# A change to a kernel

A Trainium2 kernel in Tile. Each change is traced through the code before it is run; then its result is given, and at the end why.

## The inputs

From the reference program:

~~~python
D_MODEL = 1024
BATCH = 1
SEQ = 512
DEPTH = 1
N_META = 16
GDN_HEADS = 8
GDN_DK = 128
GDN_DV = 128
CONV_WIDTH = 4
CHUNK = 64
ATT_HEADS = 8
ATT_KV_HEADS = 2
ATT_HD = 128
ATT_GROUP = ATT_HEADS // ATT_KV_HEADS
IDX_HEADS = 8
IDX_HD = 64
TOPK_MAX = 256
Q_BLOCK = 128
ROPE_THETA = 10000.0
D_FF = 4 * D_MODEL
EPS = 1e-6
GDN_QK_W = GDN_HEADS * GDN_DK
GDN_V_W = GDN_HEADS * GDN_DV
ATT_Q_W = ATT_HEADS * ATT_HD
ATT_KV_W = ATT_KV_HEADS * ATT_HD
SPLITS = (GDN_QK_W, GDN_QK_W, GDN_V_W, GDN_V_W, GDN_HEADS, GDN_HEADS,
          ATT_Q_W, ATT_KV_W, ATT_KV_W, IDX_HEADS * IDX_HD, IDX_HD, IDX_HEADS,
          D_MODEL, D_MODEL)
N_IN = sum(SPLITS)
kernel_name = "hybrid_gdn_dsa_gated_block"
_drawn_inputs = setup_inputs
def setup_inputs(seed: int = 0) -> dict:
    key = jax.random.key(seed)
    ks = jax.random.split(key, 20)
    f32 = jnp.float32
    def nrm(k, shape, scale):
        return jax.random.normal(k, shape, f32) * scale
    def gain(k, shape):
        return 1.0 + 0.02 * jax.random.normal(k, shape, f32)
    dt = jnp.exp(jax.random.uniform(ks[5], (DEPTH, GDN_HEADS), f32, math.log(1e-3), math.log(1e-1)))
    return {
        "x": jax.random.normal(ks[0], (BATCH, SEQ, D_MODEL), f32),
        "meta_tokens": nrm(ks[1], (N_META, D_MODEL), 1.0),
        "pre_mix_norm": gain(ks[2], (DEPTH, D_MODEL)),
        "w_in": nrm(ks[3], (DEPTH, D_MODEL, N_IN), D_MODEL ** -0.5),
        "conv_w": nrm(ks[4], (DEPTH, CONV_WIDTH, 2 * GDN_QK_W + GDN_V_W), CONV_WIDTH ** -0.5),
        "a_log": jnp.log(jax.random.uniform(ks[6], (DEPTH, GDN_HEADS), f32, 1.0, 16.0)),
        "dt_bias": jnp.log(jnp.expm1(dt)),
        "gdn_norm": gain(ks[7], (DEPTH, GDN_DV)),
        "w_branch_gdn": nrm(ks[8], (DEPTH, GDN_V_W, D_MODEL), GDN_V_W ** -0.5),
        "w_branch_dsa": nrm(ks[9], (DEPTH, ATT_Q_W, D_MODEL), ATT_Q_W ** -0.5),
        "w_out": nrm(ks[10], (DEPTH, D_MODEL, D_MODEL), D_MODEL ** -0.5),
        "post_mix_norm": gain(ks[11], (DEPTH, D_MODEL)),
        "pre_mlp_norm": gain(ks[12], (DEPTH, D_MODEL)),
        "w_up": nrm(ks[13], (DEPTH, D_MODEL, D_FF), D_MODEL ** -0.5),
        "w_down": nrm(ks[14], (DEPTH, D_FF, D_MODEL), D_FF ** -0.5),
        "post_mlp_norm": gain(ks[15], (DEPTH, D_MODEL)),
    }
def setup_inputs(seed=0):
    import zlib
    import numpy as np
    out = dict(_drawn_inputs(seed))
    spreads = {}
    factors = {'gdn_norm': 3.797, 'post_mix_norm': 3.79, 'pre_mlp_norm': 13.824, 'post_mlp_norm': 17.705}
    for name, (base, spread) in spreads.items():
        noise = np.random.default_rng([zlib.crc32(name.encode()), seed]).standard_normal(out[name].shape)
        drawn = base * np.exp(spread * noise) if base else spread * noise
        out[name] = __import__('jax').numpy.asarray(drawn.astype(out[name].dtype))
    for name, factor in factors.items():
        out[name] = (out[name] * factor).astype(out[name].dtype)
    return out
~~~

## The kernel

This version passes the check below. Parts that the changes do not touch are left out, as marked.

~~~python
import math
from contextlib import ExitStack
import numpy as np
import concourse.bass as bass
import concourse.tile as tile
from concourse import mybir
from concourse._compat import with_exitstack
F32 = mybir.dt.float32
F32R = mybir.dt.float32r
I32 = mybir.dt.int32
AF = mybir.ActivationFunctionType
ALU = mybir.AluOpType
AX = mybir.AxisListType
PSUM = bass.MemoryType.PSUM
DRAM = bass.MemoryType.DRAM
P = 128
D = 1024
KT = D // P
NM = 16
L = 512
T = NM + L
HT = T // 2
NH = 8
NT = L // P
DFF = 4096
EPS = 1e-6
BIG = 1e30
TOPK = 128
IDX_H = 8
IDX_D = 64
S4 = {"a": 4 * T, "b": 4 * L}
@with_exitstack
def hybrid_block(ctx: ExitStack, tc: tile.TileContext, io: dict, dbg=None):
    nc = tc.nc
    V, S, G, TE = nc.vector, nc.scalar, nc.gpsimd, nc.tensor
    def pool(name, bufs=1, stack=ctx, **kw):
        return stack.enter_context(tc.tile_pool(name=name, bufs=bufs, **kw))
    def f(ap):
        return ap.bitcast(F32)
    cst = pool("cst")
    wp = pool("wp")
    wk = pool("wk")
# ... lines 43 to 49 left out
    def ptile(name, p=None):
        return (p or pp).tile([P, 512], F32, tag="ps", name=name)
    def stile(name):
        return ptile(name, sp)
    def const(name, shape, dt=F32, tag=None):
        return cst.tile(shape, dt, tag=tag or name, name=name)
    ident = const("ident", [P, P])
    G.memset(ident, 0.0)
    G.affine_select(ident, ident, pattern=[[-1, P]], compare_op=ALU.not_equal, fill=1.0, base=0, channel_multiplier=1)
    tri1 = wk.tile([P, 2, P], F32, tag="tb", name="tri1", bufs=2)
    tri, ones = tri1[:, 0, :], tri1[:, 1, :]
    one = const("one", [P, 1])
    G.memset(one, 1.0)
    G.memset(ones, 1.0)
    G.affine_select(tri, ones, pattern=[[1, P]], compare_op=ALU.is_ge, fill=0.0, base=0, channel_multiplier=-1)
    gT = const("gT", [P, KT])
    nc.sync.dma_start(gT, io["preT"])
# ... lines 67 to 72 left out
    def wload(src, n, name):
        raw = wp.tile([P, 1024], F32, tag="raw", name=f"raw_{name}", bufs=2)
        nc.sync.dma_start(raw[:, :n], src)
        hi = wp.tile([P, 1024], F32R, tag="hl", name=f"hi_{name}", bufs=5)
        lo = wp.tile([P, 1024], F32R, tag="hl", name=f"lo_{name}", bufs=5)
        S.copy(hi[:, :n], raw[:, :n])
        V.tensor_tensor(lo[:, :n], raw[:, :n], f(hi[:, :n]), ALU.subtract)
        return hi, lo
    def rsqrt(out, a, shape, tag):
        p, n = shape
        y, t, h = (wk.tile([P, 40], F32, tag=f"rs_{x}", name=f"{x}_{tag}")[:p, :n] for x in "yth")
# ... lines 84 to 86 left out
        for it in range(3):
            if n == 1:
                V.scalar_tensor_tensor(t, y, y, h, ALU.mult, ALU.mult)
            else:
                V.tensor_tensor(t, y, y, ALU.mult)
                V.tensor_tensor(t, t, h, ALU.mult)
            V.scalar_tensor_tensor(out if it == 2 else y, t, 1.5, y, ALU.add, ALU.mult)
    def negabs(out, a):
        V.tensor_scalar(out.bitcast(I32), a.bitcast(I32), -(2**31), None, ALU.bitwise_or)
    def tokcols(t):
        return (0, NM) if t == 0 else (NM + (t - 1) * P, P)
    nhi = npool.tile([P, KT, T], F32R, name="nhi")
    nlo = npool.tile([P, KT, T], F32R, name="nlo")
    rb = const("rb", [P, T])
    sqs = wk.tile([P, T], F32, tag="ca", name="sqs", bufs=2)
    xr_ = slots.tile([P, KT, T], F32, tag="s1", name="xr")
    for k in range(KT):
# ... lines 104 to 107 left out
        sq = sqs if k == 0 else wk.tile([P, T], F32, tag="ca", name=f"xsq{k}", bufs=2)
        S.activation(sq, xr, AF.Square)
        S.activation(nhi[:, k, :], xr, AF.Copy, scale=gT[:, k : k + 1])
        V.scalar_tensor_tensor(nlo[:, k, :], xr, gT[:, k : k + 1], f(nhi[:, k, :]), ALU.mult, ALU.subtract)
        if k:
            V.tensor_tensor(sqs, sqs, sq, ALU.add)
    def token_scales():
        ssn = stile("ssn")
        rn_a = const("rn_a", [P, 5])
        rn = const("rn", [P, 5])
        V.memset(rn_a, 1.0)
        for t in range(5):
            c, n = tokcols(t)
            TE.matmul(ssn[:n, t : t + 1], sqs[:, c : c + n], one, start=True, stop=True)
        V.tensor_scalar(rn_a[:, 1:5], ssn[:, 1:5], 1.0 / D, EPS, ALU.mult, ALU.add)
        V.tensor_scalar(rn_a[:NM, 0:1], ssn[:NM, 0:1], 1.0 / D, EPS, ALU.mult, ALU.add)
        rsqrt(rn, rn_a, (P, 5), "n")
        def rows():
            pb, pc = stile("pb"), stile("pc")
            for t in range(5):
                c, n = tokcols(t)
                dg = wk.tile([P, P], F32, tag="cb", name=f"dg{t}", bufs=2)
                V.tensor_scalar(dg[:n, :n], ident[:n, :n], rn[:n, t : t + 1], None, ALU.mult)
                if t:
                    TE.matmul(pb[:, c - NM : c - NM + n], ones, dg, start=True, stop=True)
                else:
                    TE.matmul(pc[:, :n], ones[:n, :], dg[:n, :n], start=True, stop=True)
            S.copy(rb[:, :NM], pc[:, :NM])
            S.copy(rb[:, NM:], pb)
        return rn, rows
    def proj_a(w, name, moving=None, m=P, full=True):
        hi, lo = w
        mh, ml, base = moving if moving is not None else (nhi, nlo, 0 if full else NM)
        parts = [(ptile(f"pa_{name}_{i}"), c, HT) for i, c in enumerate((0, HT))] if full else [(ptile(f"pa_{name}"), 0, L)]
        for pt, c, n in parts:
            for k in range(KT):
                ws, ms = slice(k * m, (k + 1) * m), slice(base + c, base + c + n)
                TE.matmul(pt[:m, :n], hi[:, ws], mh[:, k, ms], start=(k == 0), stop=False)
                TE.matmul(pt[:m, :n], hi[:, ws], ml[:, k, ms], start=False, stop=False)
                TE.matmul(pt[:m, :n], lo[:, ws], mh[:, k, ms], start=False, stop=(k == KT - 1))
        return parts
    misc = const("misc", [96, T])
    G.memset(misc[64:96, :], 0.0)
    for pt, c, n in proj_a(w_misc, "misc", m=88):
        S.copy(misc[:88, c : c + n], pt[:88, :n])
    scp = stile("scp")
    for t in range(1, 5):
        c, n = tokcols(t)
# ... lines 156 to 164 left out
    def small(name, n=5):
        return const(name, [P, n, NH])
# ... lines 167 to 184 left out
    V.scalar_tensor_tensor(gg, gg, -1.0, ea.rearrange("p (o h) -> p o h", o=1).to_broadcast([P, 5, NH]), ALU.mult, ALU.mult)
    gcp = stile("gcp")
    g4 = gg[:, 1:5, :].rearrange("p a b -> p (a b)")
    TE.matmul(gcp[:, 8:40], tri, g4, start=True, stop=True)
    TE.matmul(gcp[:NM, 0:8], tri[:NM, :NM], gg[:NM, 0, :], start=True, stop=True)
    TE.matmul(gcp[:, 48:80], ones, g4, start=True, stop=True)
    TE.matmul(gcp[:NM, 40:48], ones[:NM, :NM], gg[:NM, 0, :], start=True, stop=True)
    gc, gl = small("gc"), small("gl")
    for dst, o in ((gc, 0), (gl, 40)):
# ... lines 194 to 196 left out
    egc, egl, kts = small("egc"), small("egl"), small("kts")
    S.activation(egc, gc, AF.Exp)
    S.activation(egl, gl, AF.Exp)
    V.tensor_tensor(kts, gl, gc, ALU.subtract)
    S.activation(kts, kts, AF.Exp)
    gtp = stile("gtp")
    TE.transpose(gtp[:32, 0:P], gc[:, 1:5, :].rearrange("p a b -> p (a b)"), ident)
    TE.transpose(gtp[:NH, P : P + NM], gc[:NM, 0, :], ident[:NM, :NM])
    gts = wk.tile([32, P + NM], F32, tag="cb", name="gts", bufs=2)
    V.tensor_copy(gts[:, 0:P], gtp[:32, 0:P])
    V.tensor_copy(gts[:NH, P : P + NM], gtp[:NH, P : P + NM])
    gcd = dr.tile([32, P], F32, name="gcd")
    gcdm = dr.tile([NH, NM], F32, name="gcdm")
    G.dma_start(gcd, gts[:, 0:P])
    G.dma_start(gcdm, gts[:NH, P : P + NM])
    egts = wk.tile([P, T], F32, tag="cb", name="egts", bufs=2)[:32, :P]
    last_exp = S.activation(egts, gts[:, 0:P], AF.Exp)
    egcd = dr.tile([32, P], F32, name="egcd")
    E = slots.tile([P, 32, P], F32, tag="s2", name="E")
    for h in range(NH):
        G.dma_start(E[:, 4 * h : 4 * h + 4, :], gcd.rearrange("(o j h) c -> h o j c", o=1, h=NH)[h].broadcast_to([P, NT, P]))
    G.dma_start(egcd, egts)
    zsp = cst.tile([P, 1024], F32, tag="st", name="zsp", bufs=2)[:NM]
    Em, Lmm = (zsp[:, o : o + P].rearrange("p (h s) -> p h s", s=NM) for o in (768, 896))
    G.dma_start(Em, gcdm.rearrange("(o a) b -> o a b", o=1).broadcast_to([NM, NH, NM]))
    ngc = small("ngc")
    V.tensor_scalar(ngc, gc, -1.0, None, ALU.mult)
    for h in range(NH):
        S.activation(Em[:, h, :], Em[:, h, :], AF.Abs, bias=ngc[:NM, 0, h : h + 1])
    def decay_abs(h):
        for i in range(4 * h, 4 * h + 4):
            S.activation(E[:, i, :], E[:, i, :], AF.Abs, bias=ngc[:, 1 + i % 4, h : h + 1])
    if dbg:
        dbg("misc", misc[:88]); dbg("gc", gc); dbg("beta", beta)
    silu = []
    def conv(g, c0, parts_of, out, name):
        cv = wk.tile([P, T], F32, tag="cv", name=f"cv_{name}", bufs=2)
        for pt, c, n in parts_of:
            S.copy(cv[:, c : c + n], pt[:, :n])
        V.tensor_tensor(cv, cv, rb, ALU.mult)
        y = wk.tile([P, T], F32, tag="y", name=f"cy_{name}", bufs=2)[:, : T - c0]
        S.activation(y, cv[:, c0:], AF.Copy, scale=convw[:, g, 3:4])
        for s in range(1, 4):
            o = max(c0, s)
            V.scalar_tensor_tensor(y[:, o - c0 :], cv[:, o - s : T - s], convw[:, g, 3 - s : 4 - s], y[:, o - c0 :], ALU.mult, ALU.add)
        with tc.issue_after(last_exp.ins):
            silu.append(S.activation(y if out is None else out, y, AF.Silu))
        return y
    kT = slots.tile([P, NH, T], F32, tag="s1", name="kT")
    ssk = const("ssk", [P, 2, 5, 4])
    G.memset(ssk[:, :, 0, :], 1.0)
    rk = const("rk", [P, 2, 5, 4])
    a1, a2, a3 = (small(x) for x in ("a1", "a2", "a3"))
    LD = 4 * (32 * P + 32)
    ld = [dr.tile([16, LD], F32, name=f"ld{x}") for x in range(2)]
    lam = slots.tile([P, 4096], F32, tag="s6", name="lam")
    lhs = slots.tile([P, 32, P], F32, tag="s3", name="lhs")
    lt = lam[:, 0:1024].rearrange("p (r s) -> p r s", s=32)
    XL = lam[:, 1024:3072].rearrange("p (i c) -> p i c", c=64)
    L1 = lam[:, 3072:4096].rearrange("p (i c) -> p i c", c=32)
    def keys(h):
        w = wload(io["w_k"][h], 1024, f"k{h}")
        sq = conv(8 + h, 0, proj_a(w, f"k{h}"), kT[:, h, :], f"k{h}")
        S.activation(sq, kT[:, h, :], AF.Square)
        ps = stile(f"kss{h}")
        for t in range(5):
            c, n = tokcols(t)
            TE.matmul(ps[:n, t : t + 1], sq[:, c : c + n], one, start=True, stop=True)
        x = h // 4
        S.copy(ssk[:, x, 1:5, h % 4], ps[:, 1:5])
        S.copy(ssk[:NM, x, 0, h % 4 : h % 4 + 1], ps[:NM, 0:1])
    def products(x):
        nonlocal last_exp
        h0 = 4 * x
        with tc.issue_after(silu[-1].ins):
            for h in range(h0, h0 + 4):
                e = E[:, 4 * h : 4 * h + 4, :]
                last_exp = S.activation(e, e, AF.Exp, scale=-1.0)
            if x == 0:
                last_exp = S.activation(Em, Em, AF.Exp, scale=-1.0)
        hh = slice(h0, h0 + 4)
        V.tensor_scalar(ssk[:, x], ssk[:, x], EPS, None, ALU.add)
        rsqrt(rk[:, x].rearrange("p a b -> p (a b)"), ssk[:, x].rearrange("p a b -> p (a b)"), (P, 20), f"k{x}")
        V.tensor_tensor(a2[:, :, hh], rk[:, x], beta[:, :, hh], ALU.mult)
        V.tensor_tensor(a1[:, :, hh], a2[:, :, hh], rk[:, x], ALU.mult)
        V.scalar_tensor_tensor(a3[:, :, hh], a1[:, :, hh], -1.0, egc[:, :, hh], ALU.mult, ALU.mult)
        for h in range(h0, h0 + 4):
            gp = stile(f"gp{h}")
            for j in range(NT):
                kt = kT[:, h, NM + j * P : NM + (j + 1) * P]
                TE.matmul(gp[:, j * P : (j + 1) * P], kt, kt, start=True, stop=True)
            for j in range(NT):
                V.scalar_tensor_tensor(lhs[:, 4 * h + j, :], gp[:, j * P : (j + 1) * P], a1[:, 1 + j, h : h + 1], E[:, 4 * h + j, :], ALU.mult, ALU.mult)
        ii = slice(16 * x, 16 * x + 16)
        G.dma_start(ld[x][:, : P * P].rearrange("i (c s) -> c i s", s=P), lhs[:, ii, :])
        for b in range(4):
            q = slice(64 * x + 16 * b, 64 * x + 16 * b + 16)
            G.dma_start(lt[q], ld[x].rearrange("i (b q) -> b i q", b=4)[b][:, : 32 * P].rearrange("i (r c) -> i r c", c=P)[:, :, 0:32])
        for q in range(2):
            r1, r2 = slice(64 * q, 64 * q + 32), slice(64 * q + 32, 64 * q + 64)
            G.tensor_copy(L1[r2, ii, :], lhs[r2, ii, r1])
        G.tensor_copy(XL[64:128, ii, :], lhs[64:128, ii, 0:64])
    for h in range(NH):
        keys(h)
        if h > 3:
            decay_abs(2 * h - 8)
            decay_abs(2 * h - 7)
        if h == 5:
            products(0)
    products(1)
    gpm = stile("gpm")
    for h in range(NH):
        TE.matmul(gpm[:NM, h * NM : (h + 1) * NM], kT[:, h, 0:NM], kT[:, h, 0:NM], start=True, stop=True)
    for h in range(NH):
        V.scalar_tensor_tensor(Lmm[:, h, :], gpm[:NM, h * NM : (h + 1) * NM], a1[:NM, 0, h : h + 1], Em[:, h, :], ALU.mult, ALU.mult)
    G.affine_select(E, E, pattern=[[0, 32], [1, P]], compare_op=ALU.is_ge, fill=0.0, base=0, channel_multiplier=-1)
    xd = dr.tile([2, 4, 16, 32, 32], F32, name="xd")
    yd = dr.tile([2, 4, 16, 32, 32], F32, name="yd")
    lm_ = dr.tile([NH, NM, NM], F32, name="lm_")
    ym_ = dr.tile([NH, NM, NM], F32, name="ym_")
    G.dma_start(lm_.rearrange("h r s -> r h s"), Lmm)
    def substitute(nlane, n, lt, x, tmp):
        G.memset(x, 0.0)
        G.memset(x.rearrange("p a b -> p (a b)")[:, 0 : n * n : n + 1], 1.0)
        for s in range(n - 1):
            a, b = n - 1 - s, s + 1
            tv = tmp[:, : a * b].rearrange("p (a b) -> p a b", b=b)
            V.tensor_tensor(tv, lt[:, s + 1 :, s : s + 1].to_broadcast([nlane, a, b]), x[:, s : s + 1, :b].to_broadcast([nlane, a, b]), ALU.mult)
            V.tensor_tensor(x[:, s + 1 :, :b], x[:, s + 1 :, :b], tv, ALU.subtract)
            yield
        V.tensor_copy(tmp.rearrange("p (a b) -> p a b", b=n), x.rearrange("p a b -> p b a"))
    Ym = const("Ym", [NM, NH, NM])
    Y = [slots.tile([P, S4[x]], F32, tag=f"s4{x}", name=f"Y{x}")[:, :2048].rearrange("p (i c) -> p i c", c=P) for x in "ab"]
    def inverse():
        lx, ltmp = (wk.tile([P, 1024], F32, tag="tb", name=f"sub{x}", bufs=2) for x in range(2))
        xl = lx.rearrange("p (a b) -> p a b", b=32)
        for x in range(2):
            G.memset(Y[x], 0.0)
        G.memset(XL[0:32, :, 32:64], 0.0)
        yield from substitute(P, 32, lt, xl, ltmp)
        for x in range(2):
            lanes = slice(64 * x, 64 * x + 64)
            G.dma_start(yd[x].rearrange("b i r s -> (b i) (r s)"), ltmp[lanes])
            G.dma_start(xd[x].rearrange("b i r s -> (b i) (r s)"), lx[lanes])
        for x in range(2):
            ii = slice(16 * x, 16 * x + 16)
            for b in range(4):
                r = slice(32 * b, 32 * b + 32)
                G.dma_start(Y[x][r, :, r], yd[x, b].rearrange("i s c -> s i c"))
                if b < 3:
                    G.dma_start((XL[r, ii, r] if b < 2 else L1[r, ii]), xd[x, b].rearrange("i r s -> r i s"))
        yield
        zl, zx = (zsp[:NH, o : o + 256].rearrange("p (a b) -> p a b", b=NM) for o in (0, 256))
        G.dma_start(zl, lm_)
        zt = zsp[:NH, 512:768]
        yield from substitute(NH, NM, zl, zx, zt)
        G.dma_start(ym_.rearrange("h s c -> h (s c)"), zt)
        G.dma_start(Ym, ym_.rearrange("h s c -> s h c"))
    inv = inverse()
    def advance(n):
        for _ in range(n):
            next(inv, None)
    vb = slots.tile([P, 32, P], F32, tag="s5", name="vb")
    vbm = cst.tile([NM, NH, P], F32, tag="st", name="vbm", bufs=2)
    for h in range(NH):
        w = wload(io["w_v"][h], 1024, f"v{h}")
        vT = conv(16 + h, 0, proj_a(w, f"v{h}"), None, f"v{h}")
        advance(3)
        ps, pm = stile(f"vtp{h}"), stile(f"vtm{h}")
        for j in range(NT):
            TE.transpose(ps[:, j * P : (j + 1) * P], vT[:, NM + j * P : NM + (j + 1) * P], ident)
        TE.transpose(pm[:NM, 0:P], vT[:, 0:NM], ident)
        for j in range(NT):
            S.mul(vb[:, 4 * h + j, :], ps[:, j * P : (j + 1) * P], a2[:, 1 + j, h : h + 1])
        S.mul(vbm[:, h, :], pm[:NM, 0:P], a2[:NM, 0, h : h + 1])
    qT = slots.tile([P, NH, L], F32, tag="s3", name="qT")
    ssq = const("ssq", [P, NT, NH])
    for h in range(NH):
        w = wload(io["w_q"][h], 1024, f"q{h}")
        q = qT[:, h, :]
        sq = conv(h, NM, proj_a(w, f"q{h}"), q, f"q{h}")
        S.activation(sq, q, AF.Square)
        ps = stile(f"qss{h}")
        for j in range(NT):
            TE.matmul(ps[:, j : j + 1], sq[:, j * P : (j + 1) * P], one, start=True, stop=True)
        S.copy(ssq[:, :, h], ps[:, 0:NT])
        pa = stile(f"qk{h}")
        for j in range(NT):
            c = j * P
            TE.matmul(pa[:, c : c + P], kT[:, h, NM + c : NM + c + P], q[:, c : c + P], start=True, stop=True)
        e = E[:, 4 * h : 4 * h + 4, :]
        V.tensor_tensor(e, pa.rearrange("p (j c) -> p j c", c=P), e, ALU.mult)
        ex = wk.tile([P, L], F32, tag="cc", name=f"qex{h}", bufs=2)
        G.dma_start(ex.rearrange("p (j c) -> p j c", c=P), egcd.rearrange("(o j h) c -> h o j c", o=1, h=NH)[h].broadcast_to([P, NT, P]))
        V.tensor_tensor(q, q, ex, ALU.mult)
        advance(4)
    rq, rqq = small("rq", NT), small("rqq", NT)
    advance(60)
    V.tensor_scalar(ssq, ssq, EPS, None, ALU.add)
    rsqrt(rq.rearrange("p a b -> p (a b)"), ssq.rearrange("p a b -> p (a b)"), (P, 32), "q")
    V.tensor_scalar(rq, rq, float(P) ** -0.5, None, ALU.mult)
    V.scalar_tensor_tensor(rqq, rq, 1.0 / P, rq, ALU.mult, ALU.mult)
    Mt = wk.tile([P, 1024], F32, tag="tb", name="Mt", bufs=2)
    for half in range(2):
        pm, py = stile(f"pm{half}"), stile(f"py{half}")
        for q in range(2):
            r1, r2 = slice(64 * q, 64 * q + 32), slice(64 * q + 32, 64 * q + 64)
            for i in range(16):
                e = half * 16 + i
                TE.matmul(pm[r1, 32 * i : 32 * i + 32], L1[r2, e, :], Y[half][r2, i, r2], start=True, stop=True)
        for q in range(2):
            r1 = slice(64 * q, 64 * q + 32)
            S.copy(Mt[r1, half * 512 : half * 512 + 512], pm[r1, :])
        for q in range(2):
            r1 = slice(64 * q, 64 * q + 32)
            for i in range(16):
                e = half * 16 + i
                TE.matmul(py[r1, 32 * i : 32 * i + 32], (L1 if q else XL)[r1, e, 0:32], Mt[r1, 32 * e : 32 * e + 32], start=True, stop=True)
        for q in range(2):
            r1, r2 = slice(64 * q, 64 * q + 32), slice(64 * q + 32, 64 * q + 64)
            S.mul(Y[half][r1, :, r2], py[r1, :].rearrange("p (a b) -> p a b", b=32), -1.0)
        V.transpose(XL[32:64, half * 16 : half * 16 + 16, 0:32], Y[half][0:32, :, 32:64])
    for qd in range(4):
        pm, py = stile(f"pm2{qd}"), stile(f"py2{qd}")
        M2 = wk.tile([64, 512], F32, tag="tb", name=f"M2{qd}", bufs=2)
        for i in range(8):
            e = qd * 8 + i
            TE.matmul(pm[:64, 64 * i : 64 * i + 64], XL[64:128, e, :], Y[e // 16][64:128, e % 16, 64:128], start=True, stop=True)
        S.copy(M2[:, :512], pm[:64, :])
        for i in range(8):
            e = qd * 8 + i
            TE.matmul(py[:64, 64 * i : 64 * i + 64], XL[0:64, e, :], M2[:, 64 * i : 64 * i + 64], start=True, stop=True)
        S.mul(Y[qd // 2][0:64, qd % 2 * 8 : qd % 2 * 8 + 8, 64:128], py[:64, :].rearrange("p (a b) -> p a b", b=64), -1.0)
    if dbg:
        pass
    def proj_b(src, name, lhs, evac, tiles=range(NT)):
        ws = [wload(src[c], 1024, f"{name}{c}") for c in range(2)]
        for t in tiles:
            pt = ptile(f"pb_{name}{t}")[:, :256]
            for k in range(KT):
                lh, ll = lhs(k, t)
                whi, wlo = (a[:, (k % 4) * 256 : (k % 4) * 256 + 256] for a in ws[k // 4])
                TE.matmul(pt, lh, whi, start=(k == 0), stop=False)
                TE.matmul(pt, lh, wlo, start=False, stop=False)
                TE.matmul(pt, ll, whi, start=False, stop=(k == KT - 1))
            evac(pt, t)
    gnh = const("gnh", [P, P])
    G.dma_start(gnh, io["gdn_norm"].broadcast_to([P, P]))
    zn = slots.tile([P, NT, D], F32, tag="s6", name="zn")
    for hf in range(4):
        def z_evac(pt, t, hf=hf):
            zg = wk.tile([P, T], F32, tag="y", name=f"zg{hf}{t}", bufs=2)[:, :256]
            S.activation(zg, pt, AF.Silu, scale=rn[:, 1 + t : 2 + t])
            V.tensor_tensor(
                zn[:, t, hf * 256 : hf * 256 + 256].rearrange("p (a b) -> p a b", b=P), zg.rearrange("p (a b) -> p a b", b=P),
                gnh.rearrange("p (o b) -> p o b", o=1).to_broadcast([P, 2, P]), ALU.mult,
            )
        proj_b(io["w_z"][hf], f"z{hf}", lambda k, t: (nhi[:, k, NM + t * P : NM + (t + 1) * P], nlo[:, k, NM + t * P : NM + (t + 1) * P]), z_evac)
    def ktok(cols, n, col, h0, name):
        ps = stile(f"ktp{name}")
        for i in range(4):
            TE.transpose(ps[:n, i * P : (i + 1) * P], kT[:, h0 + i, cols], ident)
        kt = wk.tile([P, 512], F32, tag="cc", name=f"kt{name}", bufs=2)[:n].rearrange("p (a b) -> p a b", b=P)
        V.tensor_tensor(kt, ps[:n].rearrange("p (a b) -> p a b", b=P), kts[:n, col, h0 : h0 + 4].rearrange("p (a o) -> p a o", o=1).to_broadcast([n, 4, P]), ALU.mult)
        return kt
    def hs(i):
        return slice(i * P, (i + 1) * P)
    def recurrence():
        st = cst.tile([P, NH, P], F32, tag="st", name="st_m", bufs=2)
        grp = (0, 4)
        kt = [ktok(slice(0, NM), NM, 0, h0, f"m{h0}") for h0 in grp]
        for a, h0 in enumerate(grp):
            pw, pu = stile(f"pwm{h0}"), stile(f"pum{h0}")
            for i in range(4):
                TE.matmul(pw[:NM, hs(i)], Ym[:, h0 + i, :], vbm[:, h0 + i, :], start=True, stop=True)
            wsb = wk.tile([P, 512], F32, tag="cb", name=f"wm{h0}", bufs=2)[:NM]
            S.copy(wsb, pw[:NM, :])
            for i in range(4):
                TE.matmul(pu[:, hs(i)], kt[a][:, i, :], wsb[:, hs(i)], start=True, stop=True)
            S.copy(st[:, h0 : h0 + 4, :].rearrange("p a b -> p (a b)"), pu)
        for j in range(NT):
            last = j == NT - 1
            c = slice(NM + j * P, NM + (j + 1) * P)
            st2 = None if last else cst.tile([P, NH, P], F32, tag="st", name=f"st_{j}", bufs=2)
            sso = wk.tile([P, NH], F32, tag="sso", name=f"sso{j}", bufs=2)
            osb = wk.tile([P, NH, P], F32, tag="tb", name=f"osb{j}", bufs=2)
            pk, R, pw, wsb, kt = {}, {}, {}, {}, {}
            for h0 in grp:
                pk[h0] = stile(f"pk{j}{h0}")
                for i in range(4):
                    TE.matmul(pk[h0][:, hs(i)], kT[:, h0 + i, c], st[:, h0 + i, :], start=True, stop=True)
            for h0 in grp:
                R[h0] = wk.tile([P, 512], F32, tag="ca", name=f"R{j}{h0}", bufs=2)
# ... lines 490 to 492 left out
            for h0 in grp:
                pw[h0] = stile(f"pw{j}{h0}")
                for i in range(4):
                    TE.matmul(pw[h0][:, hs(i)], Y[h0 // 4][:, 4 * i + j, :], R[h0][:, hs(i)], start=True, stop=True)
                wsb[h0] = wk.tile([P, 512], F32, tag="cb", name=f"w{j}{h0}", bufs=2)
                S.copy(wsb[h0], pw[h0])
            if not last:
                kt = [ktok(c, P, 1 + j, h0, f"{j}{h0}") for h0 in grp]
                for a, h0 in enumerate(grp):
                    pu = stile(f"pu{j}{h0}")
                    for i in range(4):
                        TE.matmul(pu[:, hs(i)], kt[a][:, i, :], wsb[h0][:, hs(i)], start=True, stop=True)
                    for i in range(4):
                        h = h0 + i
                        V.scalar_tensor_tensor(st2[:, h, :], st[:, h, :], egl[:, 1 + j, h : h + 1], pu[:, hs(i)], ALU.mult, ALU.add)
            for h0 in grp:
                po = stile(f"po{j}{h0}")
                for i in range(4):
                    h = h0 + i
                    mm = TE.matmul(po[:, hs(i)], qT[:, h, j * P : (j + 1) * P], st[:, h, :], start=True, stop=False)
                    if i:
                        tc.keep_in_program_order(mm)
                    TE.matmul(po[:, hs(i)], E[:, 4 * h + j, :], wsb[h0][:, hs(i)], start=False, stop=True)
                S.copy(osb[:, h0 : h0 + 4, :].rearrange("p a b -> p (a b)"), po)
                sq = R[h0]
                S.activation(sq, po, AF.Square)
                V.tensor_reduce(sso[:, h0 : h0 + 4], sq.rearrange("p (a b) -> p a b", b=P), AX.X, ALU.add)
            st = st2
            V.tensor_tensor(sso, sso, rqq[:, j, :], ALU.mult)
            V.tensor_scalar(sso, sso, EPS, None, ALU.add)
            ro = wk.tile([P, NH], F32, tag="ro", name=f"ro{j}", bufs=2)
# ... lines 524 to 532 left out
    def split(hi, lo, src):
        S.copy(hi, src)
        V.tensor_tensor(lo, src, f(hi), ALU.subtract)
    yhi = slots.tile([P, NH, L], F32R, tag="s1", name="yhi")
    ylo = slots.tile([P, NH, L], F32R, tag="s2", name="ylo")
    for h in range(NH):
        ps = stile(f"yt{h}")
        for j in range(NT):
            TE.transpose(ps[:, j * P : (j + 1) * P], zn[:, j, h * P : (h + 1) * P], ident)
        split(yhi[:, h, :], ylo[:, h, :], ps)
    def rope_tables(name):
        tb = wk.tile([P, 2, T], F32, tag="tb", name=f"tb_{name}", bufs=2)
        nc.sync.dma_start(tb, io[name])
        for i in range(2):
            V.tensor_tensor(tb[:, i, :], tb[:, i, :], rb, ALU.mult)
        return tb
    def rope(parts, tb, half, base, out, name, np_=P):
        for pt, c, n in parts:
            u = wk.tile([P, T], F32, tag="y", name=f"ru_{name}{c}", bufs=2)
            b = base + c
            for s in range(0, np_, half):
                d = s ^ half
                S.copy(u[d : d + half, :n], pt[s : s + half, :n])
            V.tensor_tensor(u[:np_, :n], u[:np_, :n], tb[:np_, 1, b : b + n], ALU.mult)
            o = out[:np_, c : c + n]
            V.tensor_tensor(o, pt[:np_, :n], tb[:np_, 0, b : b + n], ALU.mult)
            V.tensor_tensor(o, o, u[:np_, :n], ALU.add)
    tbi = rope_tables("rope_i")
    ik = cst.tile([P, 2, T], F32R, tag="st", name="ik", bufs=2)
    ikr = wk.tile([P, T], F32, tag="cv", name="ikr", bufs=2)
# ... lines 563 to 567 left out
    iq = slots.tile([P, 2, 4, L], F32R, tag="s3", name="iq")
    for m in range(4):
        w = wload(io["w_iq"][m], 1024, f"iq{m}")
        r = wk.tile([P, T], F32, tag="cv", name=f"iqr{m}", bufs=2)[:, :L]
        rope(proj_a(w, f"iq{m}", full=False), tbi, 32, NM, r, f"iq{m}")
        split(iq[:, 0, m, :], iq[:, 1, m, :], r)
    wi = small("wi", NT)
# ... lines 575 to 577 left out
    ak = slots.tile([P, S4["a"]], F32R, tag="s4a", name="ak").rearrange("p (x g t) -> p x g t", x=2, g=2)
    mask = slots.tile([P, S4["b"]], F32, tag="s4b", name="mask")[:, : sum(nks)]
    for i in range(NT):
        nk = nks[i]
        parts = [(0, nk)] if nk <= 512 else [(0, nk // 2), (nk // 2, nk // 2)]
        acc = mask[:, offs[i] : offs[i] + nk]
        for h in range(IDX_H):
# ... lines 585 to 587 left out
            r = wk.tile([P, T], F32, tag="ca", name=f"ir{i}{h}", bufs=2)[:, :nk]
            for o, n in parts:
                ps = stile(f"is{i}{h}{o}")
                TE.matmul(ps[:, :n], iq[rows, 0, m, qs], ik[rows, 0, o : o + n], start=True, stop=False)
                TE.matmul(ps[:, :n], iq[rows, 0, m, qs], ik[rows, 1, o : o + n], start=False, stop=False)
                TE.matmul(ps[:, :n], iq[rows, 1, m, qs], ik[rows, 0, o : o + n], start=False, stop=True)
                S.activation(r[:, o : o + n], ps[:, :n], AF.Relu)
            if h == 0:
                V.tensor_scalar(acc, r, wi[:, i, 0:1], None, ALU.mult)
            else:
                V.scalar_tensor_tensor(acc, r, wi[:, i, h : h + 1], acc, ALU.mult, ALU.add)
        if dbg:
            dbg(f"acc{i}", acc)
        tail = acc[:, nk - P : nk]
        G.affine_select(tail, tail, pattern=[[-1, P]], compare_op=ALU.is_ge, fill=-BIG, base=0, channel_multiplier=1)
    def gate(wname, m, out):
        w = wload(io[wname][m], 1024, f"{wname}{m}")
        ((pt, _, _),) = proj_a(w, f"{wname}{m}", full=False)
        V.tensor_tensor(out, pt, rb[:, NM:], ALU.mult)
        S.activation(out, out, AF.Tanh, scale=0.5)
    mg = slots.tile([P, KT, L], F32, tag="s5", name="mg")
    for m in range(KT):
        sg = wk.tile([P, T], F32, tag="cv", name=f"sga{m}", bufs=2)[:, :L]
        gate("w_ga", m, sg)
        w = wload(io["w_bg"][m], 1024, f"bg{m}")
        ((pt, _, _),) = proj_a(w, f"bg{m}", moving=(yhi, ylo, 0), full=False)
        V.scalar_tensor_tensor(mg[:, m, :], sg, 1.0, pt, ALU.add, ALU.mult)
    if dbg:
        dbg("mg", mg)
    tba = rope_tables("rope_a")
    av = [cst.tile([P, 5, 256], F32R, tag="st", name=f"av{x}", bufs=2) for x in range(2)]
    for g in range(2):
        w = wload(io["w_ak"][g], 1024, f"ak{g}")
        r = wk.tile([P, T], F32, tag="cv", name=f"akr{g}", bufs=2)
        rope(proj_a(w, f"ak{g}"), tba, 64, 0, r, f"ak{g}")
        split(ak[:, 0, g, :], ak[:, 1, g, :], r)
    for g in range(2):
        w = wload(io["w_av"][g], 1024, f"av{g}")
        vT = wk.tile([P, T], F32, tag="cv", name=f"avT{g}", bufs=2)
        for pt, c, n in proj_a(w, f"av{g}"):
            V.tensor_tensor(vT[:, c : c + n], pt[:, :n], rb[:, c : c + n], ALU.mult)
        ps, pm = stile(f"avp{g}"), stile(f"avm{g}")
        for t in range(4):
            TE.transpose(ps[:, t * P : (t + 1) * P], vT[:, t * P : (t + 1) * P], ident)
# ... lines 632 to 636 left out
    def queries(g):
        a = slots.tile([P, 2, 4, L], F32R, tag=("s6", "s3")[g], name=f"aq{g}")
        aq.append(a)
        for r_ in range(4):
            w = wload(io["w_aq"][4 * g + r_], 1024, f"aq{g}{r_}")
            r = wk.tile([P, T], F32, tag="cv", name=f"aqr{g}{r_}", bufs=2)[:, :L]
            rope(proj_a(w, f"aq{g}{r_}", full=False), tba, 64, NM, r, f"aq{g}{r_}")
            split(a[:, 0, r_, :], a[:, 1, r_, :], r)
    queries(0)
    for i in range(NT):
        nk = nks[i]
        mk = mask[:, offs[i] : offs[i] + nk]
        m8 = wk.tile([P, 8], F32, tag="m8", name=f"m8{i}", bufs=2)
        if i == 0:
            rev = wk.tile([P, 512], F32, tag="cc", name="rev", bufs=2)[:, :nk]
# ... lines 652 to 656 left out
            head = rev[:, 0:P]
            G.affine_select(head, head, pattern=[[1, P]], compare_op=ALU.is_ge, fill=-BIG, base=1 - P, channel_multiplier=1)
            V.tensor_copy(mk, rev[:, ::-1])
        else:
            for _ in range(TOPK // 8):
                V.max(m8, mk)
# ... lines 663 to 666 left out
    lms = slots.tile([P, 2, 4, T], F32, tag="s1", name="lms")
    scale = float(P) ** -0.5
    def softmax(g, i):
        nk = nks[i]
        parts = [(0, nk)] if nk <= 512 else [(0, nk // 2), (nk // 2, nk // 2)]
        qs = slice(i * P, (i + 1) * P)
        a = aq[g]
        lm = lms[:, i % 2, :, :nk]
        mx = wk.tile([P, 3, 4], F32, tag="mx", name=f"mx{i}{g}", bufs=2)
        for r_ in range(4):
            init = -3.0e38
            for pi, (o, n) in enumerate(parts):
                ps = stile(f"as{i}{g}{r_}{o}")
                TE.matmul(ps[:, :n], a[:, 0, r_, qs], ak[:, 0, g, o : o + n], start=True, stop=False)
                TE.matmul(ps[:, :n], a[:, 0, r_, qs], ak[:, 1, g, o : o + n], start=False, stop=False)
                TE.matmul(ps[:, :n], a[:, 1, r_, qs], ak[:, 0, g, o : o + n], start=False, stop=True)
                m_ = mx[:, pi, r_ : r_ + 1]
                V.tensor_tensor_reduce(
# ... lines 685 to 688 left out
        nm, sm, rs = (wk.tile([P, 4], F32, tag=x, name=f"{x}{i}{g}", bufs=2) for x in ("nm", "sm", "rs"))
# ... lines 690 to 696 left out
    def values(g, i, lm):
        a, nk = aq[g], nks[i]
        qs = slice(i * P, (i + 1) * P)
        po = stile(f"ao{i}{g}")
        ntile = -(-nk // P)
        for t in range(ntile):
            n = min(P, nk - t * P)
            ps = stile(f"apt{i}{g}{t}")
            for r_ in range(4):
                TE.transpose(ps[:n, r_ * P : (r_ + 1) * P], lm[:, r_, t * P : t * P + n], ident)
            ph = wk.tile([P, 512], F32R, tag="ca", name=f"ph{i}{g}{t}", bufs=2)
            pl = wk.tile([P, 512], F32R, tag="cb", name=f"pl{i}{g}{t}", bufs=2)
            split(ph[:n], pl[:n], ps[:n])
            vh, vl = (av[x][:n, t, g * P : (g + 1) * P] for x in range(2))
            TE.matmul(po, vh, ph[:n], start=(t == 0), stop=False)
            TE.matmul(po, vh, pl[:n], start=False, stop=False)
            TE.matmul(po, vl, ph[:n], start=False, stop=(t == ntile - 1))
        split(a[:, 0, :, qs], a[:, 1, :, qs], po.rearrange("p (a b) -> p a b", b=P))
    pend = None
# ... lines 716 to 724 left out
    sgb = slots.tile([P, KT, L], F32, tag="s2", name="sgb")
# ... lines 726 to 733 left out
    mhi = slots.tile([P, KT, L], F32R, tag="s1", name="mhi")
    mlo_ = [slots.tile([P, S4[x]], F32R, tag=f"s4{x}", name=f"mlo{x}")[:, :2048].rearrange("p (k t) -> p k t", t=L) for x in "ab"]
    mlo = [mlo_[k // 4][:, k % 4, :] for k in range(KT)]
    for m in range(KT):
# ... lines 738 to 740 left out
        for k in range(KT):
            oh, ol = (aq[k // 4][:, x, k % 4, :] for x in range(2))
            ws = slice(k * P, (k + 1) * P)
            TE.matmul(pt, hi[:, ws], oh, start=(k == 0), stop=False)
            TE.matmul(pt, hi[:, ws], ol, start=False, stop=False)
            TE.matmul(pt, lo[:, ws], oh, start=False, stop=(k == KT - 1))
        tm = wk.tile([P, T], F32, tag="y", name=f"tm{m}", bufs=2)[:, :L]
        V.scalar_tensor_tensor(tm, sgb[:, m, :], 1.0, pt, ALU.add, ALU.mult)
        V.tensor_tensor(tm, tm, mg[:, m, :], ALU.add)
        split(mhi[:, m, :], mlo[m], tm)
    h2 = slots.tile([P, NT, D], F32, tag="s3", name="h2")
    n2h = mp.tile([P, KT, L], F32R, name="n2h")
    n2l = mp.tile([P, KT, L], F32R, name="n2l")
    gx = slots.tile([P, 4, D], F32, tag="s5", name="gx")
# ... lines 755 to 757 left out
    xs = slots.tile([P, NT, D], F32, tag="s6", name="xs")
    nc.sync.dma_start(xs, io["x"].rearrange("(t p) d -> p t d", p=P))
    ss2 = const("ss2", [P, NT, 4])
    def rms(out, a, t, sc_, name):
        v = wk.tile([P, 1], F32, tag="rv", name=f"rv_{name}", bufs=2)
        if a.shape[-1] > 1:
            V.reduce_sum(v, a, axis=AX.X)
            a = v
        V.tensor_scalar(v, a, sc_, EPS, ALU.mult, ALU.add)
        rsqrt(out, v, (P, 1), name)
    def mix_done(t):
        r1 = wk.tile([P, 1], F32, tag="r1", name=f"r1{t}", bufs=2)
# ... lines 770 to 774 left out
        s1 = wk.tile([P, 1], F32, tag="s1", name=f"s1{t}", bufs=2)
        S.activation(n2, h, AF.Square, accum_out=s1)
        r2 = wk.tile([P, 1], F32, tag="r2", name=f"r2{t}", bufs=2)
        rms(r2, s1, t, 1.0 / D, f"n2{t}")
        V.scalar_tensor_tensor(n2, h, r2, gmlp, ALU.mult, ALU.mult)
        for b in range(2):
            ps = stile(f"n2t{t}{b}")
            for k in range(4):
                TE.transpose(ps[:, k * P : (k + 1) * P], n2[:, (4 * b + k) * P : (4 * b + k + 1) * P], ident)
            ts = slice(t * P, (t + 1) * P)
            split(n2h[:, 4 * b : 4 * b + 4, ts], n2l[:, 4 * b : 4 * b + 4, ts], ps.rearrange("p (a b) -> p a b", b=P))
    for n in range(8):
        half, hf = n // 4, n % 4
        def o_evac(pt, t, hf=hf):
            cs = slice(hf * 256, hf * 256 + 256)
            V.tensor_tensor(h2[:, t, cs], pt, gpost[:, cs], ALU.mult)
            jk = wk.tile([P, T], F32, tag="ca", name=f"jk{hf}{t}", bufs=2)[:, :256]
            S.activation(jk, pt, AF.Square, accum_out=ss2[:, t, hf : hf + 1])
            if hf == 3:
                mix_done(t)
# ... lines 795 to 800 left out
    gfin = wk.tile([P, D], F32, tag="tb", name="gfin", bufs=2)
    G.dma_start(gfin, io["post_mlp_norm"].broadcast_to([P, D]))
    acc_ = [slots.tile([P, S4[x]], F32, tag=f"s4{x}", name=f"macc{x}")[:, :2048].rearrange("p (t d) -> p t d", d=D) for x in "ab"]
    acc = [acc_[t // 2][:, t % 2, :] for t in range(NT)]
    ss3 = const("ss3", [P, NT, 4])
    NG = DFF // 1024
    us = {}
    def up_tile(g, i, c0, n):
        uh, ul = us[g]
        nm = f"up{g}{i}{c0}"
        hi, lo = wload(io["w_up"][8 * g + i], 1024, nm)
        pt = ptile(nm)[:, :n]
        ms = slice(c0, c0 + n)
        for k in range(KT):
            ws = slice(k * P, (k + 1) * P)
            TE.matmul(pt, hi[:, ws], n2h[:, k, ms], start=(k == 0), stop=False)
            TE.matmul(pt, hi[:, ws], n2l[:, k, ms], start=False, stop=False)
            TE.matmul(pt, lo[:, ws], n2h[:, k, ms], start=False, stop=(k == KT - 1))
        r = wk.tile([P, T], F32, tag="cv", name=f"r{nm}", bufs=2)[:, :n]
        S.activation(r, pt, AF.Relu)
        u = wk.tile([P, T], F32, tag="y", name=f"u{nm}", bufs=2)[:, :n]
        V.tensor_tensor(u, r, r, ALU.mult)
        split(uh[:, i, ms], ul[:, i, ms], u)
    def up(g):
        uh = slots.tile([P, 8, L], F32R, tag=("s2", "s6")[g % 2], name=f"uh{g}")
        ul = slots.tile([P, 8, L], F32R, tag=("s1", "s5")[g % 2], name=f"ul{g}")
        us[g] = (uh, ul)
        first = 4 if g == 0 else 0
        for c0 in (0, 256):
            for i in range(first):
                up_tile(g, i, c0, 256)
        for i in range(first, 8):
            up_tile(g, i, 0, L)
    def down(g):
        uh, ul = us[g]
        last = g == NG - 1
        def d_evac(pt, t, hf):
            cs = slice(hf * 256, hf * 256 + 256)
            a = acc[t][:, cs]
            if g == 0:
                S.copy(a, pt)
            else:
                V.tensor_tensor(a, a, pt, ALU.add)
            if not last:
                return
            jk = wk.tile([P, T], F32, tag="ca", name=f"jd{hf}{t}", bufs=2)[:, :256]
            S.activation(jk, a, AF.Square, accum_out=ss3[:, t, hf : hf + 1])
            V.tensor_tensor(a, a, gfin[:, cs], ALU.mult)
            if hf == 3:
                r3 = wk.tile([P, 1], F32, tag="r1", name=f"r3{t}", bufs=2)
                rms(r3, ss3[:, t, :], t, 1.0 / D, f"fin{t}")
                for x in (slice(0, 512), slice(512, 1024)):
                    o = acc[t][:, x]
                    V.scalar_tensor_tensor(o, o, r3, h2[:, t, x], ALU.mult, ALU.add)
                    nc.sync.dma_start(io["out"][t * P : (t + 1) * P, x], o)
        for tiles in ((0, 1), (2, 3)) if last else (range(NT),):
            for hf in range(4):
                proj_b(
# ... lines 859 to 869 left out
def layout(x, meta_tokens, pre_mix_norm, w_in, conv_w, a_log, dt_bias, gdn_norm, w_branch_gdn, w_branch_dsa, w_out,
           post_mix_norm, pre_mlp_norm, w_up, w_down, post_mlp_norm):
    def cols(w, c0, n, width=P):
        k = w.shape[0] // P
        a = np.asarray(w)[:, c0 : c0 + n * width].reshape(k, P, n, width)
        return a.transpose(2, 1, 0, 3).reshape(n, P, k * width)
    w = np.asarray(w_in)[0]
# ... lines 877 to 886 left out
    def rows(w):
        a = np.asarray(w).reshape(-1, 2, 4, P, 4, 256)
        return a.transpose(0, 4, 1, 3, 2, 5).reshape(-1, 4, 2, P, 1024)
    def table(dim):
        e = (-(np.arange(0, dim, 2, dtype=np.float32)) / np.float32(dim)).astype(np.float64)
        inv = (10000.0**e).astype(np.float32)
        ang = np.arange(T, dtype=np.float32)[None, :] * inv[:, None]
        c, s = np.cos(ang), np.sin(ang)
        r = P // dim
        return np.stack([np.tile(np.concatenate([c, c]), (r, 1)), np.tile(np.concatenate([-s, s]), (r, 1))], axis=1).astype(np.float32)
# ... lines 897 to 906 left out
OUT = "out"
def kernel(**inputs):
    import concourse.bacc as bacc
    from concourse.bass_utils import run_bass_kernel_spmd
    arrays = layout(**inputs)
    nc = bacc.Bacc("TRN2", target_bir_lowering=False, num_devices=1)
    io = {k: nc.dram_tensor(k, a.shape, mybir.dt.from_np(a.dtype), kind="ExternalInput").ap() for k, a in arrays.items()}
    io[OUT] = nc.dram_tensor(OUT, (L, D), F32, kind="ExternalOutput").ap()
    with tile.TileContext(nc) as tc:
        hybrid_block(tc, io)
    r = run_bass_kernel_spmd(nc, [arrays], core_ids=[0])
    return r.results[0][OUT].reshape(1, L, D)
~~~

## The check

Each version is built for the chip and then run in the instruction-level simulator with its race detector on. The run must end, and the outputs must be finite and agree with the reference within bounds. A version can fail by a data race, a semaphore race, a deadlock, NaN or inf, wrong values, a read of memory that it has not written, or a refusal by the build. The simulator fills memory that was never written with NaN and refuses most reads of bytes that still belong to an earlier tile. Tile gives a tile its slot at its first write; tiles of one tag take their slots in the order in which the code first writes them, while other ready work may be reordered; a deadlock over slots is found when the kernel is built.

## Change 1, to the kernel above

~~~diff
--- before.py
+++ after.py
@@ -229,12 +229,16 @@
     if dbg:
         dbg("misc", misc[:88]); dbg("gc", gc); dbg("beta", beta)
     silu = []
-    def conv(g, c0, parts_of, out, name):
-        cv = wk.tile([P, T], F32, tag="cv", name=f"cv_{name}", bufs=2)
+    def conv(g, c0, parts_of, out, name, wide=False):
+        if wide:
+            both = wk.tile([P, 2, T], F32, tag="tb", name=f"cb_{name}", bufs=2)
+            cv, y = both[:, 0, :], both[:, 1, : T - c0]
+        else:
+            cv = wk.tile([P, T], F32, tag="cv", name=f"cv_{name}", bufs=2)
+            y = wk.tile([P, T], F32, tag="y", name=f"cy_{name}", bufs=2)[:, : T - c0]
         for pt, c, n in parts_of:
             S.copy(cv[:, c : c + n], pt[:, :n])
         V.tensor_tensor(cv, cv, rb, ALU.mult)
-        y = wk.tile([P, T], F32, tag="y", name=f"cy_{name}", bufs=2)[:, : T - c0]
         S.activation(y, cv[:, c0:], AF.Copy, scale=convw[:, g, 3:4])
         for s in range(1, 4):
             o = max(c0, s)
@@ -256,7 +260,7 @@
     L1 = lam[:, 3072:4096].rearrange("p (i c) -> p i c", c=32)
     def keys(h):
         w = wload(io["w_k"][h], 1024, f"k{h}")
-        sq = conv(8 + h, 0, proj_a(w, f"k{h}"), kT[:, h, :], f"k{h}")
+        sq = conv(8 + h, 0, proj_a(w, f"k{h}"), kT[:, h, :], f"k{h}", wide=h % 4 > 1)
         S.activation(sq, kT[:, h, :], AF.Square)
         ps = stile(f"kss{h}")
         for t in range(5):
@@ -301,20 +305,17 @@
         if h > 3:
             decay_abs(2 * h - 8)
             decay_abs(2 * h - 7)
-        if h == 5:
-            products(0)
-    products(1)
-    gpm = stile("gpm")
-    for h in range(NH):
-        TE.matmul(gpm[:NM, h * NM : (h + 1) * NM], kT[:, h, 0:NM], kT[:, h, 0:NM], start=True, stop=True)
-    for h in range(NH):
-        V.scalar_tensor_tensor(Lmm[:, h, :], gpm[:NM, h * NM : (h + 1) * NM], a1[:NM, 0, h : h + 1], Em[:, h, :], ALU.mult, ALU.mult)
-    G.affine_select(E, E, pattern=[[0, 32], [1, P]], compare_op=ALU.is_ge, fill=0.0, base=0, channel_multiplier=-1)
+    products(0)
+    def products_lead():
+        gpm = stile("gpm")
+        for h in range(NH):
+            TE.matmul(gpm[:NM, h * NM : (h + 1) * NM], kT[:, h, 0:NM], kT[:, h, 0:NM], start=True, stop=True)
+        for h in range(NH):
+            V.scalar_tensor_tensor(Lmm[:, h, :], gpm[:NM, h * NM : (h + 1) * NM], a1[:NM, 0, h : h + 1], Em[:, h, :], ALU.mult, ALU.mult)
     xd = dr.tile([2, 4, 16, 32, 32], F32, name="xd")
     yd = dr.tile([2, 4, 16, 32, 32], F32, name="yd")
     lm_ = dr.tile([NH, NM, NM], F32, name="lm_")
     ym_ = dr.tile([NH, NM, NM], F32, name="ym_")
-    G.dma_start(lm_.rearrange("h r s -> r h s"), Lmm)
     def substitute(nlane, n, lt, x, tmp):
         G.memset(x, 0.0)
         G.memset(x.rearrange("p a b -> p (a b)")[:, 0 : n * n : n + 1], 1.0)
@@ -361,6 +362,11 @@
     for h in range(NH):
         w = wload(io["w_v"][h], 1024, f"v{h}")
         vT = conv(16 + h, 0, proj_a(w, f"v{h}"), None, f"v{h}")
+        if h == 0:
+            products(1)
+            products_lead()
+            G.dma_start(lm_.rearrange("h r s -> r h s"), Lmm)
+            G.affine_select(E, E, pattern=[[0, 32], [1, P]], compare_op=ALU.is_ge, fill=0.0, base=0, channel_multiplier=-1)
         advance(3)
         ps, pm = stile(f"vtp{h}"), stile(f"vtm{h}")
         for j in range(NT):
~~~

### Trace

1. The diff, hunk by hunk.
- Hunk 1 (`conv`): new flag `wide`. When set, `cv` and `y` are the two rows of one `[P, 2, T]` tile `both`, pool `wk`, tag "tb", bufs=2. Otherwise tags "cv" and "y" as before, with the `tile()` call of `y` moved up.
- Hunk 2 (`keys`): `wide=h % 4 > 1`, so heads 2, 3, 6, 7 take "tb".
- Hunk 3: `products(0)` moves from h == 5 to after the key loop. `products(1)`, the `gpm`/`Lmm` block (now `products_lead`), the `affine_select` on `E` and the DMA into `lm_` leave this place.
- Hunk 4 (value loop): those four items are emitted at h == 0, after `conv` of v0 and before `advance(3)`. Touched, among others: `E`, `lhs` (s3), `lam` (s6), `ld`, `zsp`, tag "ps" of `sp`, tag "y", the `rs_*` tags, the list `silu` and `last_exp`.

2. Size of "tb". `both` is 2 × 528 × 4 = 4224 bytes per partition. `rope_tables` already takes `[P, 2, T]` F32 on "tb", also 4224 bytes, so the slot does not grow. The earlier `tile()` call of `y` is immaterial, since the slot comes at the first write, `S.activation(y, cv[:, c0:], AF.Copy, ...)`.

3. Slot order on "tb", two slots. By first write: `tri1`, cb_k2, cb_k3, cb_k6, cb_k7, then `sub0` (`lx`), `sub1` (`ltmp`), `Mt`, and so on. Does `tri1` outlive the key loop, as it holds `tri` and `ones`? Printed readers, besides the `affine_select` that fills `tri` from `ones`, are the matmuls into `gcp` and the matmuls in `rows()` (`TE.matmul(pb[...], ones, dg, ...)`). The call of `rows()` is in lines left out. Its product `rb` is read by `V.tensor_tensor(cv, cv, rb, ALU.mult)` in the first `conv`, so it is emitted before keys(0). A later reader of `tri` or `ones` is not printed, and the stretch from `keys` to `inverse` is printed whole with none. By the printed lines `tri1` is therefore released without needing any key head.

4. Running the tag by hand. cb_k2 takes the free slot. cb_k3 waits for `tri1`. cb_k6 waits for cb_k2, whose last readers are the five `TE.matmul(ps[:n, t : t + 1], sq[:, c : c + n], one, ...)` of keys(2). cb_k7 waits for cb_k3 likewise. `lx`, first written by `G.memset(x, 0.0)`, waits for a release by keys(6); `ltmp` for keys(7). Each wait points to earlier code, and keys(6), keys(7) need nothing from the inverse. No cycle forms here.

5. Contents of `both`. With c0 = 0, `parts_of` is (0, 264) and (264, 264); the two `S.copy` fill row 0, columns 0 to 527. The Copy activation fills row 1 in full, T − 0 = 528 columns. The taps read `cv[:, o - s : T - s]` for s = 1..3, columns 0..526, 0..525, 0..524, all in row 0, and write row 1 only. Row 1 begins at byte 2112, a multiple of 4. Every byte read is written under the name `both` first, and input and output do not overlap except the elementwise `cv` on `cv` and `y` on `y`.

6. `products(0)` after the loop. It reads `E[:, 0:16]`, which needs `decay_abs` for heads 0..3: h = 4 does 0, 1; h = 5 does 2, 3; h = 6 does 4, 5; h = 7 does 6, 7. All are emitted before. `ssk[:, 0]` comes from keys(0..3) and the memset; `kT` from the same. Abs still precedes Exp for each slice of `E`.

7. Ordering edges on ScalarE. Could `issue_after` close a loop? keys(0..7) Silu all follow the `egts` Exp. The Exps of products(0) follow `silu[-1]` = Silu k7. Silu v0 follows `last_exp` = the `Em` Exp of products(0). The Exps of products(1) follow `silu[-1]` = Silu v0. Silu v1 to v7 and the query Silus follow the last Exp of products(1). Every edge names an instruction traced earlier, so the edges alone are a chain.

8. Could the chain combine with slots into a loop? The Exps of products(1) need Silu v0, `decay_abs` 4..7, and no slot (in place on `E`). Silu v0 needs the "cv" and "y" tiles of v0, which wait on cv_k4/k5 and cy_k4/k5, all released in keys. Silu v1 needs those Exps, which do not depend on v1. Tile cy_v0 (`vT`) stays live across products(1) until the transposes `TE.transpose(ps[...], vT[...], ident)`. products(1) and `products_lead` take nothing on "y" or "cv"; they take `stile` gp4..gp7 and `gpm`, plus `rs_y`, `rs_t`, `rs_h`. Each gp tile is released by its four `scalar_tensor_tensor` into `lhs`, which need `a1`, `E` and no `vT`. Then vtp0, vtm0 take slots. The `bufs` of `sp` are left out, but no `stile` is held open across the inserted block, so the demand is unchanged.

9. First `advance(3)` against `lt`. The first `next` reads all 128 partitions of `lt`. Partitions 0..63 are written by the DMAs of products(0), 64..127 by those of products(1) (`q = slice(64 * x + 16 * b, ...)`). Hunk 4 puts `products(1)` above `advance(3)` at h == 0, so the writer precedes the reader in trace order. `L1[r2, ii]` and `XL[64:128, ii]` for `ii` = 16..31 are written there too, far ahead of the `Mt` loop.

10. The `E` mask. `affine_select` zeroes the lower triangle, which `lhs` needs unmasked. Order at h == 0: products(1) reads `E[:, 16:32]`, products(0) read `E[:, 0:16]` earlier, and the mask comes last. Its next reader is `V.tensor_tensor(e, pa..., e, ALU.mult)` in the query loop. Values match the earlier order, and Tile tracks the write after read.

11. Meta tokens. `products_lead` reads `a1[:NM, 0, h]` for h = 0..7: heads 0..3 from products(0), 4..7 from products(1), called one line above. `Em` is exponentiated in products(0). `Lmm` goes to `lm_` at h == 0. `G.dma_start(zl, lm_)` comes after 31 yields plus one; the value loop gives 24 steps, so it falls in the query loop. `lm_` is defined before the loop. `gpm` uses single start/stop matmuls on disjoint columns, 8 × 16 = 128.

12. Other slots. `lhs` (s3) is first written in products(0) and released after products(1); `qT` follows in the query loop. On "st", `zsp` then `vbm` keep their order. `vb` (s5) shares no slot with the moved block. GpSimd now runs the ld/lt DMAs, `lm_`, the mask, then the inverse's memsets, none waiting on later code.

13. Weighing. No fault is found in the printed lines. The riskiest new accesses are the read of `lt[64:128]` in the first substitution step, closed by `products(1)` standing before `advance(3)`, and the "tb" slot of cb_k3, closed by the release of `tri1` after the `gcp` and `rows()` matmuls. The remaining risk is a scheduling deadlock from the new order edges with slot waits, which steps 4, 7 and 8 do not produce. The version is expected to pass.

Verdict before the run: it passes the check (chance of passing: 87 in 100).

### Result

The version passed the check.

## Why change 1 passed

A near version read memory that it had not written, or went out of bounds:

~~~text
RuntimeError: Attempt to read data for sbuf tensor a1_349 (id: 59) accessed memory that's uninitialized
~~~

From that version to this one:

~~~diff
--- before.py
+++ after.py
@@ -307,14 +307,14 @@
             decay_abs(2 * h - 7)
     products(0)
-    gpm = stile("gpm")
-    for h in range(NH):
-        TE.matmul(gpm[:NM, h * NM : (h + 1) * NM], kT[:, h, 0:NM], kT[:, h, 0:NM], start=True, stop=True)
-    for h in range(NH):
-        V.scalar_tensor_tensor(Lmm[:, h, :], gpm[:NM, h * NM : (h + 1) * NM], a1[:NM, 0, h : h + 1], Em[:, h, :], ALU.mult, ALU.mult)
+    def products_lead():
+        gpm = stile("gpm")
+        for h in range(NH):
+            TE.matmul(gpm[:NM, h * NM : (h + 1) * NM], kT[:, h, 0:NM], kT[:, h, 0:NM], start=True, stop=True)
+        for h in range(NH):
+            V.scalar_tensor_tensor(Lmm[:, h, :], gpm[:NM, h * NM : (h + 1) * NM], a1[:NM, 0, h : h + 1], Em[:, h, :], ALU.mult, ALU.mult)
     xd = dr.tile([2, 4, 16, 32, 32], F32, name="xd")
     yd = dr.tile([2, 4, 16, 32, 32], F32, name="yd")
     lm_ = dr.tile([NH, NM, NM], F32, name="lm_")
     ym_ = dr.tile([NH, NM, NM], F32, name="ym_")
-    G.dma_start(lm_.rearrange("h r s -> r h s"), Lmm)
     def substitute(nlane, n, lt, x, tmp):
         G.memset(x, 0.0)
@@ -365,4 +365,6 @@
         if h == 0:
             products(1)
+            products_lead()
+            G.dma_start(lm_.rearrange("h r s -> r h s"), Lmm)
             G.affine_select(E, E, pattern=[[0, 32], [1, P]], compare_op=ALU.is_ge, fill=0.0, base=0, channel_multiplier=-1)
         advance(3)
~~~

The exposed place is the read of `a1[:NM, 0, h : h + 1]` for h = 0..7 in the loop that fills `Lmm`. The only printed writer of `a1` is `V.tensor_tensor(a1[:, :, hh], a2[:, :, hh], rk[:, x], ALU.mult)` in `products(x)`, with `hh = slice(h0, h0 + 4)`: heads 0..3 for x = 0, heads 4..7 for x = 1. In the original kernel `products(1)` stood directly above the `gpm` block and protected that read. The change moves `products(1)` into the value loop, so the block has to follow it.

The near version left the block right after `products(0)`. Its trips h = 4..7 were traced before any write of those columns of `a1`. The message names `a1_349` as uninitialized; it names no instruction, but the trips h = 4..7 of this loop are the only printed reads of `a1` in that version with no write traced before them.

The deciding rule comes from the order of the code: Tile ties a read to the writes traced before it, so a writer traced later gives no wait. The message shows the refusal of the unwritten bytes. This version calls `products_lead()` one line below `products(1)` under `if h == 0`. The DMA into `lm_` follows it, so `Lmm` is complete when copied. `advance(3)` comes after all of these, which covers partitions 64..127 of `lt` in the same way. Behaviour on a chip: not run.

The trace in hindsight. Step 11 decided it: it split the read of `a1` into heads 0..3 from `products(0)` and heads 4..7 from `products(1)`, called one line above `products_lead()`. Step 9 closed the same risk for `lt`. Step 13 named `lt` and the "tb" slot as riskiest and omitted `a1`, where the near version broke. Step 3 rested on left-out lines for the call of `rows()` and for other readers of `tri1`; step 8 rested on the left-out `bufs` of `sp`. The pass settles both, and the doubt in step 13 about a deadlock from the `issue_after` edges and slot waits.

To carry over. When a call that writes one slice of a tile (here `products(1)`, heads 4..7 of `a1`) is moved later in a Tile kernel, list every reader of that slice and check that each, with the DMAs that carry its result, is still traced below the moved call.
